# A change to a kernel

A Trainium2 kernel in Tile. Each change is traced through the code before it is run; then its result is given, and at the end why.

## The inputs

From the reference program:

~~~python
D_MODEL = 1024
BATCH = 1
SEQ = 512
DEPTH = 1
DEC_BATCH = 1
DEC_SEQ = 64
PAST_LEN = 256
CHUNK = 64
N_MEM = 256
EPS = 1e-6
HG_HEADS = 8
HG_KD = 128
HG_VD = 128
HG_WIDTH = HG_HEADS * HG_VD
GLA_BLOCK = 16
DF_HEADS = 8
DF_HD = 64
DF_VD = 2 * DF_HD
DF_WIDTH = DF_HEADS * DF_VD
Q_BLOCK = 128
MEM_HEADS = 4
MEM_HD = 256
MEM_WIDTH = MEM_HEADS * MEM_HD
N_BRANCH = 3
BR_WIDTH = HG_WIDTH
COL_SIZES = (HG_HEADS * HG_KD, HG_HEADS * HG_KD, HG_WIDTH, HG_WIDTH,
             DF_HEADS * 2 * DF_HD, DF_HEADS * 2 * DF_HD, DF_WIDTH, DF_WIDTH,
             MEM_WIDTH, MEM_WIDTH, N_BRANCH * D_MODEL)
IN_COLS = sum(COL_SIZES)
kernel_name = 'hgrn2_diffattn_gated_streaming_encoder_step'
_first_inputs = setup_inputs
_narrow_inputs = setup_inputs
~~~

The reference program's inputs, by name, type and shape:

~~~text
x_prompt: float32 [1, 512, 1024]
x_sample: float32 [1, 64, 1024]
mem_prompt: float32 [1, 256, 1024]
cache_diff_k: float32 [1, 1, 256, 8, 2, 64]
cache_diff_v: float32 [1, 1, 256, 8, 128]
cache_mem_k: float32 [1, 1, 256, 4, 256]
cache_mem_v: float32 [1, 1, 256, 4, 256]
state_hgrn: float32 [1, 1, 8, 128, 128]
g_norm: float32 [1, 1024]
w_in: float32 [1, 1024, 13312]
hg_lb_logits: float32 [2, 1024]
g_hg_out: float32 [1, 128]
g_dq: float32 [1, 64]
g_dk: float32 [1, 64]
lam_q1: float32 [1, 64]
lam_k1: float32 [1, 64]
lam_q2: float32 [1, 64]
lam_k2: float32 [1, 64]
g_dsub: float32 [1, 128]
g_mem: float32 [1, 1024]
w_mkv: float32 [1, 1024, 2048]
g_mq: float32 [1, 256]
g_mk: float32 [1, 256]
w_branch: float32 [1, 3, 1024, 1024]
w_out: float32 [1, 1024, 1024]
~~~

## The kernel

This version passes the check below. Parts that the changes do not touch are left out, as marked.

~~~python
from collections import deque
from contextlib import ExitStack
import numpy as np
import concourse.bacc as bacc
import concourse.bass as bass
import concourse.tile as tile
from concourse import mybir
from concourse._compat import with_exitstack
from concourse.bass_utils import run_bass_kernel_spmd
from concourse.masks import make_identity
F32 = mybir.dt.float32
F32R = mybir.dt.float32r
# ... lines 13 to 17 left out
P = 128
D = 1024
NK = D // P
T = 512
TS = 64
TT = T + TS
TH = TT // 2
NT = T // P
# ... lines 26 to 32 left out
CW = 256
NRAW = 3
NUNIT = 8
HQ, HF, HI, ZA, DQ, DK, DV, ZB, MQ, ZM, GR = [1024 * i for i in range(11)]
class Slots:
    def __init__(self):
        self.free, self.pools, self.of, self.n = deque(), [], {}, 0
    def add(self, pool, n):
        for _ in range(n):
            self.free.append(len(self.pools))
            self.pools.append(pool)
    def get(self, dt=F32):
        i = self.free.popleft()
        self.n += 1
        t = self.pools[i].tile([P, SLOT], dt, tag=f"slot{i}", name=f"slot{i}_{self.n}")
        self.of[id(t)] = t, i
        return t
    def put(self, *ts):
        self.free.extend(self.of.pop(id(t))[1] for t in ts)
@with_exitstack
def encoder_step(ctx, tc, ins, outs):
    nc = tc.nc
    ve, se, ge, pe, sy = nc.vector, nc.scalar, nc.gpsimd, nc.tensor, nc.sync
    I = ins
    (y_p, y_s, st_p, st_s, dk_p, dv_p, dk_s, dv_s, mk_p, mv_p) = outs
    def pool(name, bufs, **kw):
        return ctx.enter_context(tc.tile_pool(name=name, bufs=bufs, **kw))
    cst = pool("cst", 1)
    xp = pool("xp", 1)
    raws = pool("raws", NRAW)
# ... lines 63 to 65 left out
    base = pool("base", 1)
    psd = pool("psd", 3, space=PSUM)
    psx = pool("psx", 1, space=PSUM)
    slots = Slots()
    abanks = deque(psx.tile([P, 512], F32, name=f"abank{i}") for i in range(5))
    cnt = [0]
    def nm(s):
        cnt[0] += 1
        return f"{s}_{cnt[0]}"
# ... lines 75 to 78 left out
    def put(*bs):
        abanks.extend(bs)
    def dbank():
        return psd.tile([P, 512], F32, tag="d", name=nm("d"))
    def small(w, tag, parts=P, bufs=2, dt=F32, pool=None):
        return (pool or sm).tile([parts, w], dt, tag=tag, name=nm(tag), bufs=bufs)
    srows = {}
    HS0, HS1 = slice(0, TS), slice(TS, P)
    def sample_rows(key, w=CW, n=2, rows=HS0):
        ts = srows.setdefault(key, [])
        if len(ts) < n:
            ts.append((cst if rows is HS0 else hpool).tile([P, w], F32, name=nm("pad" + key)))
            ge.memset(ts[-1][HS1 if rows is HS0 else HS0, :], 0.0)
        else:
            ts.append(ts.pop(0))
# ... lines 94 to 98 left out
    xh = xp.tile([P, NK, TT], F32R, name="xh")
    xl = xp.tile([P, NK, TT], F32R, name="xl")
    xs2 = xp.tile([P, NK, 2 * TS], F32R, name="xs2")
    NBASE = 32
    NMORE = 15
    slots.add(base, NBASE)
    def rstd(out, ss, n):
        ge.tensor_scalar(out=out, in0=ss, scalar1=1.0 / n, scalar2=EPS, op0=ALU.mult, op1=ALU.add)
# ... lines 107 to 109 left out
    def load_x(t):
        rows = P if t < NT else TS
        src = I["x_prompt"][0, t * P : (t + 1) * P, :] if t < NT else I["x_sample"][0]
        ab = slots.get(), slots.get()
        for i in range(2):
            sy.dma_start(out=ab[i][0:rows, 0:512], in_=src[:, 512 * i : 512 * i + 512])
        xt.append((*ab, rows))
    class Job:
        def __init__(self, src, c0, kind, evac, name, pre=None, lhs=None):
            self.src, self.c0, self.kind, self.evac, self.name, self.pre, self.lhs = src, c0, kind, evac, name, pre, lhs
            self.raw, self.gate, self.last, self.up, self.dst, self.n = [], None, False, False, None, None
    class Unit:
# ... lines 122 to 144 stand in the diff
    def conv_next(limit, now=False):
        if not ops or ops[0][0] >= limit or len(jobs[ops[0][0]].raw) <= ops[0][1]:
            return False
        if len(units) >= NUNIT and not units[-NUNIT].done:
            return False
        ops.popleft()[2](now)
# ... lines 151 to 157 stand in the diff
            u = Unit(width)
            units.append(u)
            j.units.append(u)
# ... lines 161 to 171 stand in the diff
            else:
                later(wait, fhi) if wait else fhi()
                later(wait + 1, flo)
        if j.kind == "T":
            j.readers = [2, 2]
# ... lines 177 to 182 stand in the diff
                for h in range(2):
                    ops.append((i, kh, lambda now, kh=kh, h=h: split(j.raw[kh][:, 2 * h : 2 * h + 2, :], CW, kh, now)))
        else:
            j.readers = [3, 5]
            part = lambda kh, c: j.raw[kh][:, :, c * P : (c + 1) * P]
            sums = {}
            def add(name, a, b, e):
                slot = slots.get()
                v = sums[name] = slot[:, 0:512].rearrange("p (k c) -> p k c", c=P)
                e.tensor_tensor(out=v, in0=a, in1=b, op=ALU.add)
                return slot
            def op_t2(now):
                t1 = add("t1", part(0, 0), part(0, 1), ve)
                t2 = add("t2", sums["t1"], part(1, 1), ve)
                sums["slots"] = t1, t2, add("t3", part(0, 1), part(1, 1), ve)
                for kh in (0, 1, 0, 1):
                    read(kh)
                split(sums["t2"], P, None, now, ve, 1)
            def op_t1(now):
                t4 = add("t4", sums["t2"], part(1, 0), ve)
                slot2 = sums["slots"][1]
                later(2, lambda: slots.put(slot2))
                sums["t4slot"] = t4
                read(1)
                split(sums["t1"], P, None, now, ve, 0, sums["slots"][0])
            ops.append((i, 0, lambda now: split(part(0, 0), P, 0, now, ve)))
            ops.append((i, 1, op_t2))
            ops.append((i, 1, op_t1))
            ops.append((i, 1, lambda now: split(part(1, 0), P, 1, now, ve)))
            ops.append((i, 1, lambda now: split(sums["t3"], P, None, now, ve, 0, sums["slots"][2])))
            ops.append((i, 1, lambda now: split(part(1, 1), P, 1, now, ve)))
            ops.append((i, 1, lambda now: split(sums["t4"], P, None, now, ve, 0, sums["t4slot"])))
    def mms(j):
# ... lines 216 to 221 stand in the diff
                u.done = True
        if j.kind == "S":
            yield from strassen(j, unit)
        elif j.kind == "T":
            hi, lo = j.lhs()
            def group(blk, half, ps, k0, k1):
                sl = slice(half * TH, (half + 1) * TH)
                n = 3 * k0
                for k in range(k0, k1):
                    u = unit(2 * blk + k // 4)
                    for w, x in ((u.hi, hi), (u.hi, lo), (u.lo, hi)):
                        pe.matmul(out=ps[:, 0:TH], lhsT=w[:, k % 4, :], rhs=x(k)[:, sl], start=(n == 0), stop=(n == 23))
                        n += 1
                        if n == 12:
                            u.done = half == 1
                            yield
                if k1 == NK:
                    u.done = half == 1
                    later(1, lambda: j.evac(blk, half, ps[:, 0:TH]))
                yield
            groups = [(blk, half) for blk in range(2) for half in range(2)]
            if j.gate:
                early = [(blk, half, dbank()) for blk, half in groups[0:3]]
                k0 = j.there()
                for g in early:
                    yield from group(*g, 0, k0)
                while len(yT[j.n]) < 8:
                    yield
                j.gate()
                for g in early:
                    yield from group(*g, k0, NK)
# ... lines 253 to 258 stand in the diff
            def prompt(t2):
                ps = dbank()
                for t in range(2):
                    sl = slice((2 * t2 + t) * P, (2 * t2 + t + 1) * P)
                    n = 0
                    for k in range(NK):
                        u = unit(k // 2)
                        for x, w in ((hi, u.hi), (hi, u.lo), (lo, u.hi)):
                            pe.matmul(out=ps[:, t * CW : (t + 1) * CW], lhsT=x(k)[:, sl], rhs=w[:, k % 2, :], start=(n == 0), stop=(n == 23))
                            n += 1
                            if n == 12 or (n == 24 and t == 0):
                                yield
                later(1, lambda: j.evac(t2, ps))
                yield
            def sample():
                ps = dbank()
                n = 0
                for k in range(NK):
                    u = unit(k // 2)
                    for w in (u.hi, u.lo):
                        pe.matmul(out=ps[:, 0:CW], lhsT=st[:, k, :], rhs=w[:, k % 2, :], start=(n == 0), stop=(n == 15))
                        n += 1
                other = small(CW, "lower", P)
                to, of = (HS1, HS0) if j.up else (HS0, HS1)
                later(1, lambda: se.activation(out=other[to], in_=ps[of, 0:CW], func=AF.Copy))
                later(2, lambda: j.evac("s", ps[to, 0:CW], other[to]))
                yield
            if st is not None and j.last:
                yield from sample()
            for t2 in range(ntok // 2):
                yield from prompt(t2)
            if st is not None and not j.last:
                yield from sample()
            done()
    XS = []
    cmb = []
    def operand(name):
# ... lines 296 to 298 left out
        i, kh = int(name[1]) - 1, int(name[2]) - 1
        sl = slice(i * TH, (i + 1) * TH)
        return (lambda k: xh[:, 4 * kh + k, sl]), (lambda k: xl[:, 4 * kh + k, sl])
    def build_XS():
        X = XS[0]
        quarter = lambda x, i, kh, k2: x[:, 4 * kh + 2 * k2 : 4 * kh + 2 * k2 + 2, i * TH : (i + 1) * TH].bitcast(F32)
        def tt(e, out, a, b, op=ALU.subtract):
            e.tensor_tensor(out=out, in0=a, in1=b, op=op)
        for k2 in range(2):
            q = lambda i, kh: tuple(quarter(x, i - 1, kh - 1, k2) for x in (xh, xl))
            (h11, l11), (h12, l12), (h21, l21), (h22, l22) = (q(i, kh) for i, kh in ((1, 1), (1, 2), (2, 1), (2, 2)))
# ... lines 310 to 314 left out
            tt(ve, s1, s1, t, ALU.add)
# ... lines 316 to 322 left out
            tt(ve, s3, s3, t, ALU.add)
# ... lines 324 to 326 left out
            for n, x in enumerate((s1, s2, s3, s4)):
                hi, lo = (X[:, hl, n, 2 * k2 : 2 * k2 + 2, :] for hl in range(2))
                se.activation(out=hi, in_=x, func=AF.Copy)
# ... lines 330 to 337 left out
    def strassen(j, unit):
        if not cmb:
            cmb.extend(slots.get() for _ in range(3))
        a, b, c = [cmb[i][:, odd[0] * TH : (odd[0] + 1) * TH] for i in range(3)]
        odd[0] ^= 1
        add = lambda out, ps, x: ve.tensor_tensor(out=out, in0=ps, in1=x, op=ALU.add)
        def out(blk, half, place):
            return j.dst(blk, half) if j.dst else place
        def neg(blk, half, place, in0, in1):
            to = out(blk, half, place)
            ve.scalar_tensor_tensor(out=to, in0=in0, scalar=-1.0, in1=in1, op0=ALU.mult, op1=ALU.subtract)
            later(1, lambda: j.evac(blk, half, to))
        def pos(blk, half, place, ps, x):
            to = out(blk, half, place)
            add(to, ps, x)
            later(1, lambda: j.evac(blk, half, to))
        copy = lambda to, ps: se.activation(out=to, in_=ps, func=AF.Copy)
        order = (("A11", 0, 1, lambda ps: copy(a, ps)),
                 ("S2", 1, 1, lambda ps: add(a, ps, a)),
                 ("S1", 2, 1, lambda ps: copy(c, ps)),
                 ("A12", 0, 0, lambda ps: j.evac(0, 0, ps)),
                 ("S3", 1, 2, lambda ps: (add(b, ps, a), neg(1, 1, c, c, b))),
                 ("S4", 2, 0, lambda ps: neg(1, 0, a, ps, a)),
                 ("A22", 3, 1, lambda ps: pos(0, 1, b, ps, b)))
        last = (3, 4, 5, 6)
        banks = {}
        for p, (name, bk, first, then) in enumerate(order):
            if first == 1:
                banks[bk] = dbank()[:, 0:TH]
            ps = banks[bk]
            hi, lo = operand(name)
            u = unit(p)
            n = 0
            for k in range(4):
                for w, x in ((u.hi, hi), (u.hi, lo), (u.lo, hi)):
                    stop = n == 11 and (p == last[bk] or (bk == 1 and p == 1))
                    pe.matmul(out=ps, lhsT=w[:, k, :], rhs=x(k), start=bool(first and n == 0), stop=stop, skip_group_check=True)
                    n += 1
            u.done = True
            later(1, lambda ps=ps, then=then: then(ps))
            yield
    def before(job, fn):
        old = job.pre
        def pre():
# ... lines 382 to 384 left out
        job.pre = pre
    active = deque()
    def push(gen, rate):
        active.append([gen, rate, 0.0])
    tick = [0]
    due = {}
    def later(n, fn):
        due.setdefault(tick[0] + n, []).append(fn)
# ... lines 393 to 408 left out
    def run_jobs():
        for i, j in enumerate(jobs):
# ... lines 411 to 425 left out
        sy.dma_start(out=rows[r : r + n, 0:w], in_=ap.rearrange("(a b) -> a b", b=w))
# ... lines 427 to 436 left out
        sy.dma_start(out=rows[36:37, 0:64], in_=I["g_dq"])
        sy.dma_start(out=rows[36:37, 64:128], in_=I["g_dq"])
        sy.dma_start(out=gk_b, in_=I["g_dk"][0].partition_broadcast(P))
# ... lines 440 to 449 left out
        ps = abanks.popleft()
# ... lines 451 to 457 left out
        ve.tensor_tensor(out=mx, in0=l0, in1=l1, op=ALU.max)
        ve.tensor_tensor(out=e0, in0=l0, in1=mx, op=ALU.subtract)
        ve.tensor_tensor(out=e1, in0=l1, in1=mx, op=ALU.subtract)
        se.activation(out=e0, in_=e0, func=AF.Exp)
        se.activation(out=e1, in_=e1, func=AF.Exp)
        ve.tensor_tensor(out=e1, in0=e1, in1=e0, op=ALU.add)
        ve.reciprocal(out=e1, in_=e1)
        ve.tensor_tensor(out=lb, in0=e0, in1=e1, op=ALU.mult)
        ve.tensor_scalar(out=oml, in0=lb, scalar1=-1.0, scalar2=1.0, op0=ALU.mult, op1=ALU.add)
        ve.tensor_scalar(out=ghg, in0=cols[:, 32:33], scalar1=0.5, scalar2=None, op0=ALU.mult)
        ve.tensor_scalar(out=gds, in0=cols[:, 33:34], scalar1=(1.0 - LAM_INIT) * 0.5, scalar2=None, op0=ALU.mult)
        ve.tensor_scalar(out=gmq, in0=cols[:, 34:36], scalar1=1.0 / 16.0, scalar2=None, op0=ALU.mult)
        ve.tensor_scalar(out=gdq, in0=cols[:, 36:37], scalar1=0.125, scalar2=None, op0=ALU.mult)
# ... lines 471 to 473 left out
        ve.tensor_reduce(out=sx, in_=lamv[:, 0::2, :], axis=AX, op=ALU.add)
        se.activation(out=sx, in_=sx, func=AF.Exp)
        ve.tensor_tensor(out=nlam, in0=sx[:, 1:2], in1=sx[:, 0:1], op=ALU.subtract)
        ve.tensor_scalar(out=nlam, in0=nlam, scalar1=-LAM_INIT, scalar2=None, op0=ALU.add)
# ... lines 478 to 494 left out
        ve.tensor_scalar(out=rs[0:rw], in0=ss[0:rw, 0:1], scalar1=ss[0:rw, 1:2], scalar2=EPS, op0=ALU.add, op1=ALU.add)
# ... lines 496 to 499 left out
    def prep_xT(t, between=None):
        a, b, rw = xt[t]
        c0 = t * P
        for i, s in enumerate((a, b)):
# ... lines 504 to 506 left out
            src = ps[:, 0 : 4 * rw].rearrange("p (k c) -> p k c", k=4)
# ... lines 508 to 519 left out
    xN = lambda: ((lambda k: xh[:, k, :]), (lambda k: xl[:, k, :]), xs2, NT)
    w_in = I["w_in"][0].rearrange("(k p) c -> p k c", p=P)
    w_mkv = I["w_mkv"][0].rearrange("(k p) c -> p k c", p=P)
    w_br = [I["w_branch"][0, n].rearrange("(k p) c -> p k c", p=P) for n in range(3)]
    w_out = I["w_out"][0].rearrange("(k p) c -> p k c", p=P)
# ... lines 525 to 567 left out
        se.activation(out=dst, in_=ps, func=AF.Tanh, scale=0.5)
        later(1, lambda: ve.scalar_tensor_tensor(out=dst, in0=dst, scalar=1.0, in1=ps, op0=ALU.add, op1=ALU.mult))
    def gate_jobs(z0, store, kind="S"):
        def evac(blk, half, ps):
            if blk not in store:
                store[blk] = slots.get()
            silu2(store[blk][:, half * TH : (half + 1) * TH], ps)
        return Job(w_in, z0, kind, evac, "z", lhs=xT)
    def nat_evac(store, key, rows=HS0):
        def evac(t2, ps, lower=None):
            if t2 == "s":
                s = sample_rows(key if rows is HS0 else "up" + key, rows=rows)
                ve.tensor_tensor(out=s[rows], in0=ps, in1=lower, op=ALU.add)
                store[key + "s"] = s
            else:
                s = slots.get()
                se.activation(out=s[:, 0:512], in_=ps, func=AF.Copy)
                store[key, t2] = s
        return evac
    def split_slot(x):
        hi, lo = slots.get(F32R), slots.get(F32R)
        def fhi():
            se.activation(out=hi[:, 0:512], in_=x[:, 0:512], func=AF.Copy)
        def flo():
# ... lines 592 to 596 left out
    def finish_heads(n, ob, ons, ohp, j, gcol, z, r0=None):
# ... lines 598 to 602 left out
        src = ob
        if r0 is not None:
            se.activation(out=on[:, 0:512], in_=ob, func=AF.Copy)
            src = on[:, 0:512]
# ... lines 607 to 610 left out
        se.activation(out=sq[:, 0:512], in_=src, func=AF.Square)
        yield
        ve.tensor_reduce(out=ss[:, 0:4], in_=sq[:, 0:512].rearrange("p (a b) -> p a b", a=4), axis=AX, op=ALU.add)
        yield
        se.activation(out=sq[0:TS, 0:P], in_=ons[0:TS], func=AF.Square, accum_out=ss[0:TS, 4:5])
# ... lines 616 to 623 left out
        ve.tensor_tensor(out=o3, in0=src.rearrange("p (a b) -> p a b", a=4), in1=rs[:, 0:4].unsqueeze(2).to_broadcast([P, 4, P]), op=ALU.mult)
        if r0 is None:
            put(ob)
        se.activation(out=ons[0:TS], in_=ons[0:TS], func=AF.Copy, scale=rs[0:TS, 4:5])
# ... lines 628 to 635 left out
        ve.scalar_tensor_tensor(out=tmp[:, 0:T], in0=pt, scalar=gcol, in1=z[:, 0:T], op0=ALU.mult, op1=ALU.mult)
# ... lines 637 to 641 left out
        ve.scalar_tensor_tensor(out=tmp[:, T:TT], in0=pts[:, 0:TS], scalar=gcol, in1=z[:, T:TT], op0=ALU.mult, op1=ALU.mult)
# ... lines 643 to 647 left out
    hpool = hstack.enter_context(tc.tile_pool(name="hgrn", bufs=1))
# ... lines 649 to 689 left out
        lo, up = slice(0, 16), slice(16, 32)
# ... lines 691 to 695 left out
        ve.tensor_tensor_scan(out=F[:, 0:TT], data0=f[:, 0:TT], data1=fsj, initial=0.0, op0=ALU.mult, op1=ALU.max)
        yield
        ve.tensor_tensor_scan(out=R[:, 0:TT][:, ::-1], data0=f[:, 1 : TT + 1][:, ::-1], data1=m16[:, ::-1], initial=0.0, op0=ALU.mult, op1=ALU.max)
# ... lines 699 to 714 left out
        ve.reciprocal(out=R5[:, :, lo], in_=R5[:, :, lo])
        yield
        ve.tensor_tensor_scan(out=X, data0=U[:, 0:36], data1=m8[:, 0, :], initial=0.0, op0=ALU.mult, op1=ALU.max)
        ve.tensor_tensor_scan(out=Y[:, ::-1], data0=U[:, 2:38][:, ::-1], data1=m8[:, 1, :][:, ::-1], initial=0.0, op0=ALU.mult, op1=ALU.max)
# ... lines 719 to 733 left out
        ve.reciprocal(out=F5[:, :, up], in_=F5[:, :, up])
# ... lines 735 to 787 left out
        se.activation(out=kET[:, 0:512], in_=a3, func=AF.Copy)
# ... lines 789 to 793 left out
        se.activation(out=kETs[HS1], in_=a2[HS1, 0:P], func=AF.Copy)
# ... lines 795 to 813 left out
        ve.scalar_tensor_tensor(out=Ss, in0=s0[:, j, :], scalar=Tc[:, 4:5], in1=a5[:, 0:P], op0=ALU.mult, op1=ALU.add)
        se.activation(out=ons[0:TS], in_=a5[0:TS, P : 2 * P], func=AF.Copy)
# ... lines 816 to 822 left out
        sy.dma_start(out=st_p[0, 0, h], in_=S[:, 3 * P : 4 * P])
        sy.dma_start(out=st_s[0, 0, h], in_=Ss)
# ... lines 825 to 828 left out
    def hgrn_jobs(hp):
        A = {"z": {}}
        c0 = hp * CW
# ... lines 832 to 835 left out
        def ev_f(blk, half, ps):
# ... lines 837 to 841 left out
            sl = slice(half * TH, (half + 1) * TH)
# ... lines 843 to 925 left out
    def diff_prep_k(A, hp):
# ... lines 927 to 929 left out
        c0 = hp * CW
        for t2 in range(2):
            sy.dma_start(out=dk_p[0, 0].rearrange("(t p) h c e -> p t (h c e)", p=P)[:, 2 * t2 : 2 * t2 + 2, c0 : c0 + CW],
                         in_=A["k", t2][:, 0:512].rearrange("p (t c) -> p t c", t=2))
        sy.dma_start(out=dk_s[0, 0].rearrange("t h c e -> t (h c e)")[:, c0 : c0 + CW], in_=A["ks"][0:TS])
        A["kready"] = True
        yield
    def diff_pair(hp, A):
        st = {}
# ... lines 939 to 1085 left out
        for j, y0 in ((0, 0), (1, 14)):
            for d, fn in enumerate((build_q, build_k, build_s)):
                todo.setdefault(y0 + 2 * d, []).append((4, fn, (j,)))
            for i in range(NT + 1):
                for rank, (d, fn) in enumerate(((D_VAL, values), (D_TR, transp), (D_COMB, combine), (0, lambda j, i: scores(j, i, 0)),
                                                (1, lambda j, i: scores(j, i, 1)))):
                    todo.setdefault(y0 + 7 + 2 * i + d, []).append((rank, fn, (j, i)))
# ... lines 1093 to 1098 left out
    def diff_cache(hp, A):
        c0 = hp * CW
        ck, cv = A["ck"], A["cv"] = slots.get(), slots.get()
        sy.dma_start(out=ck[:, 0:512].rearrange("p (t c) -> p t c", t=2),
                     in_=I["cache_diff_k"][0, 0].rearrange("(t p) h c e -> p t (h c e)", p=P)[:, :, c0 : c0 + CW])
        sy.dma_start(out=cv[:, 0:512].rearrange("p (t c) -> p t c", t=2),
                     in_=I["cache_diff_v"][0, 0].rearrange("(t p) h e -> p t (h e)", p=P)[:, :, c0 : c0 + CW])
    def diff_jobs(hp):
        A = {"z": {}}
        c0 = hp * CW
        def ev_v(t2, ps, lower=None, base_ev=nat_evac(A, "v")):
            base_ev(t2, ps, lower)
            if t2 == "s":
                sy.dma_start(out=dv_s[0, 0].rearrange("t h e -> t (h e)")[:, c0 : c0 + CW], in_=A["vs"][0:TS])
            else:
                sy.dma_start(out=dv_p[0, 0].rearrange("(t p) h e -> p t (h e)", p=P)[:, 2 * t2 : 2 * t2 + 2, c0 : c0 + CW],
                             in_=A["v", t2][:, 0:512].rearrange("p (t c) -> p t c", t=2))
        jq = Job(w_in, DQ + c0, "N", nat_evac(A, "q"), "dq", lhs=xN)
        jk = Job(w_in, DK + c0, "N", nat_evac(A, "k"), "dk", lhs=xN, pre=lambda: push(diff_prep_q(A), 1.0))
        jv = Job(w_in, DV + c0, "N", ev_v, "dv", lhs=xN, pre=lambda: push(diff_prep_k(A, hp), 1.0))
        jz = gate_jobs(ZB + c0, A["z"])
        return A, [jq, jk, jv, jz]
    mT = {}
    def mem_prep():
        mt = [(slots.get(), slots.get()) for _ in range(2)]
        for t in range(2):
            for s in range(2):
                sy.dma_start(out=mt[t][s][:, 0:512], in_=I["mem_prompt"][0, t * P : (t + 1) * P, s * 512 : (s + 1) * 512])
# ... lines 1127 to 1129 left out
        ssm = small(4, "ssm", bufs=1)
        rsm = small(2, "rsm", bufs=1)
# ... lines 1132 to 1137 left out
        ge.tensor_tensor(out=rsm, in0=ss2[:, :, 0], in1=ss2[:, :, 1], op=ALU.add)
        rstd(rsm, rsm, D)
# ... lines 1140 to 1144 left out
        memx.extend(mt)
        yield
    memx = []
    def mem_transposes():
        mt = memx
        for k2 in range(4):
# ... lines 1151 to 1153 left out
            for kk in range(2):
                k = 2 * k2 + kk
                for t in range(2):
                    pe.transpose(ps[:, kk * CW + t * P : kk * CW + (t + 1) * P], mt[t][k // 4][:, (k % 4) * P : (k % 4 + 1) * P], ident)
            yield
            for kk in range(2):
                k = 2 * k2 + kk
                g = cols[:, 8 + k : 9 + k]
                hi, lo = (mT[hl, k2][:, kk * CW : (kk + 1) * CW] for hl in "hl")
                se.activation(out=hi, in_=ps[:, kk * CW : (kk + 1) * CW], func=AF.Copy, scale=g)
                ve.scalar_tensor_tensor(out=lo, in0=ps[:, kk * CW : (kk + 1) * CW], scalar=g, in1=hi.bitcast(F32), op0=ALU.mult, op1=ALU.subtract)
# ... lines 1165 to 1173 left out
    def mT_load():
        for key, src in mT_d.items():
            x = mT[key] = slots.get(F32R)
            sy.dma_start(out=x[:, 0:512].bitcast(F32), in_=src)
# ... lines 1178 to 1180 left out
    def mem_k_prep(h, mk):
        yield from norm_256([mk], gain=gmk[0][:, 0:256])
        if h == 3:
            slots.put(gmk[0])
        src = mk[:, 0:512].rearrange("p (t c) -> p t c", t=2)
        sy.dma_start(out=mem_d["k"][h], in_=src)
        sy.dma_start(out=mk_p[0, 0].rearrange("(t p) h c -> p t h c", p=P)[:, :, h, :], in_=src)
        slots.put(mk)
        yield
    def mem_jobs_kv(h):
        def ev_k(t2, ps, lower=None):
            mk = slots.get()
            se.activation(out=mk[:, 0:512], in_=ps, func=AF.Copy)
            push(mem_k_prep(h, mk), 1.0)
        def ev_v(t2, ps, lower=None):
            v = slots.get()
            se.activation(out=v[:, 0:512], in_=ps, func=AF.Copy)
            src = v[:, 0:512].rearrange("p (t c) -> p t c", t=2)
            sy.dma_start(out=mem_d["v"][h], in_=src)
            sy.dma_start(out=mv_p[0, 0].rearrange("(t p) h c -> p t h c", p=P)[:, :, h, :], in_=src)
            slots.put(v)
        return [Job(w_mkv, h * CW, "N", ev_k, "mk", lhs=mN), Job(w_mkv, D + h * CW, "N", ev_v, "mv", lhs=mN)]
    def mem_kv(h, A):
# ... lines 1204 to 1209 left out
        ps = yield from bank()
# ... lines 1211 to 1213 left out
        yield
        hi, lo = slots.get(F32R), slots.get(F32R)
        se.activation(out=hi[:, 0:512], in_=ps, func=AF.Copy)
        slots.put(mk)
        yield
        ve.tensor_tensor(out=lo[:, 0:512], in0=ps, in1=hi[:, 0:512].bitcast(F32), op=ALU.subtract)
        put(ps)
        for _ in range(2):
            yield
        A["mkT"] = hi, lo
        yield
# ... lines 1225 to 1242 stand in the diff
            sy.dma_start(out=A["q", t2][:, 0:512].rearrange("p (t c) -> p t c", t=2), in_=mq_d[h][t2])
        A["qs"] = sample_rows("q")
        sy.dma_start(out=A["qs"][0:TS], in_=mq_d[h][2])
        for _ in range(3):
            yield
        ck = slots.get()
        sy.dma_start(out=ck[:, 0:512].rearrange("p (t c) -> p t c", t=2), in_=I["cache_mem_k"][0, 0].rearrange("(t p) h c -> p t h c", p=P)[:, :, h, :])
        yield from norm_256([A["q", 0], A["q", 1]], A["qs"][0:TS])
        yield
        hi, lo = A["qT"] = [slots.get(F32R) for _ in range(2)], [slots.get(F32R) for _ in range(2)]
        for b in range(2):
            pj = yield from bank()
            for t in range(NT):
                pe.transpose(pj[:, t * P : (t + 1) * P], A["q", t // 2][:, (t % 2) * CW + b * P : (t % 2) * CW + (b + 1) * P], ident)
            yield
            se.activation(out=hi[b][:, 0:T], in_=pj, func=AF.Copy, scale=gmq[:, b : b + 1])
# ... lines 1259 to 1262 left out
        ps = yield from bank()
# ... lines 1264 to 1268 left out
        se.activation(out=ckT[:, 0:512], in_=ps, func=AF.Copy)
# ... lines 1270 to 1273 left out
        if not qsT:
            qsT.append(cst.tile([P, 2 * P], F32, name="qsT"))
            ge.memset(qsT[0], 0.0)
        qs = A["qsT"] = qsT[0]
        ps = yield from bank()
# ... lines 1279 to 1281 left out
        for b in range(2):
            se.activation(out=qs[:, b * P : b * P + TS], in_=ps[:, b * P : b * P + TS], func=AF.Copy, scale=gmq[:, b : b + 1])
# ... lines 1284 to 1286 left out
    def mem_head(h, A):
        st = {}
# ... lines 1289 to 1292 left out
        (qh, ql), (kh, kl) = A["qT"], A["mkT"]
        cv = A["cv"] = slots.get()
        sy.dma_start(out=cv[:, 0:512].rearrange("p (t c) -> p t c", t=2), in_=I["cache_mem_v"][0, 0].rearrange("(t p) h c -> p t h c", p=P)[:, :, h, :])
        def scores(i):
            R = P
            sc = yield from bank()
            if i == NT:
                for b in range(2):
                    pe.matmul(out=sc[:, 0:256], lhsT=A["qsT"][:, b * P : (b + 1) * P], rhs=A["ckT"][:, b * 256 : (b + 1) * 256], start=(b == 0), stop=(b == 1))
                qs_read.add(h)
            else:
                n = 0
                for b in range(2):
                    for q, k in ((qh, kh), (qh, kl), (ql, kh)):
                        pe.matmul(out=sc[:, 0:256], lhsT=q[b][:, i * P : (i + 1) * P], rhs=k[:, b * 256 : (b + 1) * 256], start=(n == 0), stop=(n == 5))
                        n += 1
                if i == NT - 1:
                    slots.put(*qh, *ql, kh, kl)
            mx = small(1, "mx1", bufs=4)
            zz = small(1, "zz1", bufs=4)
# ... lines 1313 to 1321 left out
        def normalise(i):
# ... lines 1323 to 1325 left out
            se.activation(out=e[0:R, 0:256], in_=e[0:R, 0:256], func=AF.Copy, scale=zz[0:R])
        def transp(i):
            smp = i == NT
            e = st[i][0]
            if i == 0:
                st["pt"] = []
                for _ in range(2):
                    st["pt"].append((yield from bank()))
# ... lines 1334 to 1338 left out
            def fsmp():
                se.activation(out=e[:, 256 : 256 + 2 * TS].rearrange("p (a b) -> p a b", a=2),
                              in_=ps[:, 0 : 2 * P].rearrange("p (a b) -> p a b", a=2)[:, :, 0:TS], func=AF.Copy)
# ... lines 1342 to 1346 left out
            if i < NT - 1:
                return
            pT = st["pT"] = [(slots.get(F32R), slots.get(F32R)) for _ in range(2)]
            def fhi(t):
                se.activation(out=pT[t][0][:, 0:T], in_=st["pt"][t], func=AF.Copy)
            def flo(t):
                ve.tensor_tensor(out=pT[t][1][:, 0:T], in0=st["pt"][t], in1=pT[t][0][:, 0:T].bitcast(F32), op=ALU.subtract)
                put(st["pt"][t])
            for t in range(2):
                later(1 + t, lambda t=t: fhi(t))
                later(2 + t, lambda t=t: flo(t))
# ... lines 1358 to 1373 left out
        def values_smp():
            os_ = yield from bank()
            e = st[NT][0]
# ... lines 1377 to 1388 left out
        for i in range(NT + 1):
            for rank, (d, fn) in enumerate(((5, transp), (3, normalise), (0, scores))):
                todo.setdefault(2 * i + d, []).append((rank + 1, fn, (i,)))
        todo.setdefault(2 * NT + 7, []).append((0, values_smp, ()))
        for b in range(2):
            todo.setdefault(2 * NT + 7 + b, []).append((0, values, (b,)))
# ... lines 1395 to 1404 left out
    h2 = {}
# ... lines 1406 to 1409 left out
    def h_store(to, b):
        sy.dma_start(out=to[b], in_=h2[b][:, 0:TT])
        slots.put(h2.pop(b))
    def h_load(of, b):
        h2[b] = slots.get()
        sy.dma_start(out=h2[b][:, 0:TT], in_=of[b])
    def g_store(n, b):
        g = gates.pop(b)
        sy.dma_start(out=g_d[n][b], in_=g[:, 0:TT])
# ... lines 1419 to 1421 left out
        sy.dma_start(out=g[:, 0:TT], in_=g_d[n][b])
        return g
    def gated(b):
        g = gates.pop(b)
        ve.scalar_tensor_tensor(out=h2[b][:, 0:TT], in0=g[:, 0:TT], scalar=1.0, in1=h2[b][:, 0:TT], op0=ALU.add, op1=ALU.mult)
        slots.put(g)
        later(1, lambda: h_store(h_d[0], b))
    def gr_jobs(n, kinds="SSSS"):
        out = []
        for c in range(4):
# ... lines 1432 to 1436 left out
            def evac(blk, half, src, c=c, dst=dst):
                b = 2 * c + blk
                sl = slice(half * TH, (half + 1) * TH)
                g = dst(blk, half)
                se.activation(out=g, in_=src, func=AF.Tanh, scale=0.5)
                seen[b] = seen.get(b, 0) + 1
                if n == 0 and seen[b] == 1:
                    h_load(r_d, b)
                if seen[b] == 2:
                    seen.pop(b)
                    later(2, lambda: g_store(n, b) if n else gated(b))
            seen = {}
            j = Job(w_in, GR + n * D + c * CW, kinds[c], evac, f"gr{n}", lhs=xT)
            if kinds[c] == "S":
                j.dst = dst
            out.append(j)
        return out
    def branch_jobs(n):
        out = []
        for c in range(4):
            def evac(blk, half, ps, c=c):
                b = 2 * c + blk
                sl = slice(half * TH, (half + 1) * TH)
                if n == 0:
                    if half == 0:
                        h2[b] = slots.get()
                    se.activation(out=h2[b][:, sl], in_=ps, func=AF.Copy)
                    if half == 1:
                        later(1, lambda: h_store(r_d, b))
                    return
                g = gates[b]
                ve.scalar_tensor_tensor(out=g[:, sl], in0=g[:, sl], scalar=1.0, in1=ps, op0=ALU.add, op1=ALU.mult)
                ve.tensor_tensor(out=h2[b][:, sl], in0=h2[b][:, sl], in1=g[:, sl], op=ALU.add)
                def f1():
                    if n == 1:
                        se.activation(out=xh[:, b, sl], in_=h2[b][:, sl], func=AF.Copy)
                        later(1, f2)
                    if half == 1:
                        slots.put(gates.pop(b))
                        if n == 2:
                            h_store(h_d[2], b)
                def f2():
                    ve.tensor_tensor(out=xl[:, b, sl], in0=h2[b][:, sl], in1=xh[:, b, sl].bitcast(F32), op=ALU.subtract)
                    if half == 1:
                        se.activation(out=xs2[:, b, 0:TS], in_=xh[:, b, T:TT].bitcast(F32), func=AF.Copy)
                        ve.tensor_copy(xs2[:, b, TS : 2 * TS], xl[:, b, T:TT].bitcast(F32))
                        slots.put(h2.pop(b))
                later(1, f1)
            j = Job(w_br[n], c * CW, "T", evac, f"br{n}", lhs=yTT(n))
            j.n = n
            if n:
                def pre(c=c):
# ... lines 1489 to 1493 left out
                    load(2 * c + 1)
                    if c < 3:
                        later(5, lambda: load(2 * c + 2))
                before(j, pre)
            j.there = lambda: y_there(n)
            out.append(j)
        return out
    def y_there(n):
        spare[n] = 4
        while len(yT[n]) < 4:
            weave()
# ... lines 1505 to 1535 stand in the diff
            yield
        yield from gen
    LAST_A, LAST_B = 1.1, 1.25
    seq = []
    late = []
    def push_hgrn(hp, A):
        rate = LAST_A if hp == 3 else 1.0
        push(hgrn(hp, 0, A), rate)
        push(after(12, hgrn(hp, 1, A)), rate)
    for hp in range(4):
        A, js = hgrn_jobs(hp)
        if late:
            before(js[0], late.pop())
        late.append(lambda hp=hp, A=A: push_hgrn(hp, A))
        seq += js
    def y_hurry(n=2):
        hurry[0] = n
    def mem_start():
        gmk.append(slots.get())
        sy.dma_start(out=gmk[0][:, 0:256], in_=I["g_mk"][0].partition_broadcast(P))
    def early_y(n, m=6):
        spare[n] = m
    def end_hgrn():
        while due:
            weave()
# ... lines 1561 to 1567 stand in the diff
    br = branch_jobs(0)
    br[0].gate = end_hgrn
    before(br[1], lambda: push(build_XS(), 1.0))
    before(br[3], lambda: later(4, mT_load))
    seq += br
    kv = [j for h in range(4) for j in mem_jobs_kv(h)]
    gr = gr_jobs(0) + gr_jobs(2) + gr_jobs(1, "SSST")
    before(kv[0], lambda: (y_free(0), mem_start()))
    for c in range(4):
        seq += kv[2 * c : 2 * c + 1] + gr[c : c + 1] + kv[2 * c + 1 : 2 * c + 2]
    MA = [{"z": {}} for h in range(4)]
    zs = [gate_jobs(ZM + h * CW, MA[h]["z"]) for h in range(4)]
# ... lines 1580 to 1588 left out
        before(zs[h], lambda h=h: mem_next(h))
    DA = [diff_jobs(hp) for hp in range(4)]
    DJ = [js for _, js in DA]
# ... lines 1592 to 1595 left out
    def xs_end():
        cmb_free()
        mstack.close()
        slots.add(ctx.enter_context(tc.tile_pool(name="more", bufs=1)), NMORE)
        spare[2] = 5
    for hp in range(4):
        before(DJ[hp][2], lambda hp=hp: diff_cache(hp, DA[hp][0]))
# ... lines 1603 to 1605 left out
        before(j, lambda hp=hp: push_pair(hp))
# ... lines 1607 to 1616 left out
    js = out_jobs()
    js[-1].last = True
    before(js[0], drain)
    before(js[0], lambda: y_free(1))
    seq += js
    jobs.extend(seq)
    for i, j in enumerate(jobs):
        plan(i, j)
    with tc.manual_schedule():
        one, ga, gb = slots.get(), slots.get(), slots.get()
        ve.memset(one[0:1, 0:P], 1.0)
        se.activation(out=one[0:1, 0:P], in_=one[0:1, 0:P], func=AF.Copy)
        for i, g in enumerate((ga, gb)):
            se.dma_start(out=g[0:1, 0:512], in_=I["g_norm"][:, 512 * i : 512 * i + 512])
# ... lines 1631 to 1633 left out
        for t in range(1, NT + 1):
# ... lines 1635 to 1637 left out
        for g in (ga, gb):
            gn.append(abanks.popleft())
# ... lines 1640 to 1679 left out
_INS = ["x_prompt", "x_sample", "mem_prompt", "cache_diff_k", "cache_diff_v", "cache_mem_k", "cache_mem_v", "state_hgrn", "g_norm", "w_in",
        "hg_lb_logits", "g_hg_out", "g_dq", "g_dk", "lam_q1", "lam_k1", "lam_q2", "lam_k2", "g_dsub", "g_mem", "w_mkv", "g_mq", "g_mk",
        "w_branch", "w_out"]
_OUTS = [(1, 512, 1024), (1, 64, 1024), (1, 1, 8, 128, 128), (1, 1, 8, 128, 128), (1, 1, 512, 8, 2, 64), (1, 1, 512, 8, 128),
         (1, 1, 64, 8, 2, 64), (1, 1, 64, 8, 128), (1, 1, 256, 4, 256), (1, 1, 256, 4, 256)]
def kernel(**inputs):
    nc = bacc.Bacc("TRN2", target_bir_lowering=False, num_devices=1)
    arrays, ins = {}, {}
    for name in _INS:
        a = np.ascontiguousarray(inputs[name])
        arrays[f"in_{name}_dram"] = a
        ins[name] = nc.dram_tensor(f"in_{name}_dram", a.shape, mybir.dt.from_np(a.dtype), kind="ExternalInput").ap()
    outs = [nc.dram_tensor(f"out_{i}_dram", s, F32, kind="ExternalOutput").ap() for i, s in enumerate(_OUTS)]
# ... lines 1693 to 1696 left out
~~~

## The check

Each version is built for the chip and then run in the instruction-level simulator with its race detector on. The run must end, and the outputs must be finite and agree with the reference within bounds. A version can fail by a data race, a semaphore race, a deadlock, NaN or inf, wrong values, a read of memory that it has not written, or a refusal by the build. The simulator fills memory that was never written with NaN and refuses most reads of bytes that still belong to an earlier tile. Tile gives a tile its slot at its first write; tiles of one tag take their slots in the order in which the code first writes them, while other ready work may be reordered; a deadlock over slots is found when the kernel is built.

## Change 1, to the kernel above

~~~diff
--- before.py
+++ after.py
@@ -122,23 +122,26 @@
         def __init__(self, width):
             tile = lambda tag: whls.tile([P, 512], F32R, tag=tag, name=nm(tag)).rearrange("p (k c) -> p k c", c=width)
             self.hi, self.lo, self.done = tile("wh"), tile("wl"), False
+            self.made = False
     lo_n = [0]
     LO_GE = 16
     def lo_engine():
         lo_n[0] += 1
         return ge if lo_n[0] % 2 == 0 and lo_n[0] <= LO_GE else ve
     jobs = []
+    parts = []
     halves = []
     units = []
     ops = deque()
     def load_next(limit):
         n = len(halves)
-        i, kh = n // 2, n % 2
-        if i >= min(len(jobs), limit) or (n >= NRAW and halves[n - NRAW][2]):
+        if n >= len(parts) or parts[n][0] >= limit or (n >= NRAW and halves[n - NRAW][2]):
             return False
+        i, kh = parts[n]
         j = jobs[i]
-        r = raws.tile([P, 4, CW], F32, tag="raw", name=nm("raw"))
-        sy.dma_start(out=r, in_=j.src[:, 4 * kh : 4 * kh + 4, j.c0 : j.c0 + CW])
+        nk, w = (2, 2 * CW) if j.kind == "W" else (4, CW)
+        r = raws.tile([P, 4 * CW], F32, tag="raw", name=nm("raw")).rearrange("p (k c) -> p k c", c=w)
+        sy.dma_start(out=r, in_=j.src[:, nk * kh : nk * kh + nk, j.c0 : j.c0 + w])
         j.raw.append(r)
         halves.append([j, kh, j.readers[kh]])
         return True
@@ -151,7 +154,8 @@
         return True
     def plan(i, j):
         j.units = []
-        base = 2 * i
+        base = len(parts)
+        parts.extend((i, q) for q in range(4 if j.kind == "W" else 2))
         def read(kh):
             halves[base + kh][2] -= 1
         def split(src, width, kh, now, eng=None, wait=0, free=None):
@@ -161,11 +165,15 @@
             def fhi():
                 se.activation(out=u.hi, in_=src, func=AF.Copy)
             def flo():
+                if u.made:
+                    return
+                u.made = True
                 (eng or lo_engine()).tensor_tensor(out=u.lo, in0=src, in1=u.hi.bitcast(F32), op=ALU.subtract)
                 if free:
                     slots.put(free)
                 if kh is not None:
                     read(kh) if now else later(1, lambda: read(kh))
+            u.make = flo
             if now:
                 fhi()
                 flo()
@@ -177,6 +185,11 @@
             for blk in range(2):
                 for kh in range(2):
                     ops.append((i, kh, lambda now, blk=blk, kh=kh: split(j.raw[kh][:, :, blk * P : (blk + 1) * P], P, kh, now)))
+        elif j.kind == "W":
+            j.readers = [2] * 4
+            for q in range(4):
+                for kk in range(2):
+                    ops.append((i, q, lambda now, q=q, kk=kk: split(j.raw[q][:, kk : kk + 1, :], 2 * CW, q, now)))
         elif j.kind == "N":
             j.readers = [2, 2]
             for kh in range(2):
@@ -216,6 +229,8 @@
         def unit(n):
             while len(j.units) <= n:
                 assert conv_next(len(jobs)), (j.name, n)
+            if j.kind == "W":
+                j.units[n].make()
             return j.units[n]
         def done():
             for u in j.units:
@@ -253,6 +268,43 @@
                 groups = groups[3:]
             for blk, half in groups:
                 yield from group(blk, half, dbank(), 0, NK)
+            done()
+        elif j.kind == "W":
+            hi, lo, st, ntok = j.lhs()
+            def tile_of(t, last):
+                ps = dbank()
+                n = 0
+                for k in range(NK):
+                    u = unit(k)
+                    for x, w in ((hi, u.hi), (hi, u.lo), (lo, u.hi)):
+                        pe.matmul(out=ps, lhsT=x(k)[:, t * P : (t + 1) * P], rhs=w[:, 0, :], start=(n == 0), stop=(n == 23))
+                        n += 1
+                        if n % 6 == 0 and n < 24:
+                            yield
+                    u.done = last
+                later(1, lambda: j.evac(t, ps))
+                yield
+            def sample(last):
+                ps = dbank()
+                n = 0
+                for k in range(NK):
+                    u = unit(k)
+                    for w in (u.hi, u.lo):
+                        pe.matmul(out=ps, lhsT=st[:, k, :], rhs=w[:, 0, :], start=(n == 0), stop=(n == 15))
+                        n += 1
+                        if n % 6 == 0:
+                            yield
+                    u.done = last
+                other = slots.get()
+                later(1, lambda: se.activation(out=other[HS0, 0:512], in_=ps[HS1], func=AF.Copy))
+                later(2, lambda: (j.evac("s", ps[HS0], other[HS0, 0:512]), slots.put(other)))
+                yield
+            for t in range(ntok):
+                yield from tile_of(t, j.last and t == ntok - 1)
+                if j.last and t == 0:
+                    yield from sample(False)
+            if not j.last:
+                yield from sample(True)
             done()
         else:
             hi, lo, st, ntok = j.lhs()
@@ -1225,18 +1277,20 @@
     qsT = []
     qs_read = set()
     mq_d = [[drams.tile([P, 2, CW], F32, name=f"mq{h}_{t2}") for t2 in range(2)] + [drams.tile([TS, CW], F32, name=f"mqs{h}")] for h in range(4)]
-    def mem_job_q(h):
-        def evac(t2, ps, lower=None):
-            if t2 == "s":
-                s = small(CW, "mqs", TS, pool=hpool)
-                ve.tensor_tensor(out=s, in0=ps, in1=lower, op=ALU.add)
-                sy.dma_start(out=mq_d[h][2], in_=s)
-                return
+    def mem_job_q(h2):
+        def evac(t, ps, lower=None):
             s = slots.get()
-            se.activation(out=s[:, 0:512], in_=ps, func=AF.Copy)
-            sy.dma_start(out=mq_d[h][t2], in_=s[:, 0:512].rearrange("p (t c) -> p t c", t=2))
+            r = P
+            if t == "s":
+                r = TS
+                ve.tensor_tensor(out=s[0:TS, 0:512], in0=ps, in1=lower, op=ALU.add)
+            else:
+                se.activation(out=s[:, 0:512], in_=ps, func=AF.Copy)
+            for n in range(2):
+                to = mq_d[2 * h2 + n]
+                sy.dma_start(out=to[2] if t == "s" else to[t // 2][:, t % 2, :], in_=s[0:r, n * CW : (n + 1) * CW])
             slots.put(s)
-        return Job(w_in, MQ + h * CW, "N", evac, "mq", lhs=xN)
+        return Job(w_in, MQ + h2 * 512, "W", evac, "mq", lhs=xN)
     def mem_q_prep(h, A):
         for t2 in range(2):
             A["q", t2] = slots.get()
@@ -1505,31 +1559,26 @@
         return min(6, len(yT[n]))
     def out_jobs():
         out = []
-        for c in range(4):
-            c0 = c * CW
+        for c0 in (0, 512):
             xr = {}
             def pre(c0=c0, xr=xr):
-                for t2 in range(2):
-                    xr[t2] = slots.get()
-                    sy.dma_start(out=xr[t2][:, 0:512].rearrange("p (t c) -> p t c", t=2),
-                                 in_=I["x_prompt"][0].rearrange("(t p) c -> p t c", p=P)[:, 2 * t2 : 2 * t2 + 2, c0 : c0 + CW])
-                xr["s"] = slots.get()
-                sy.dma_start(out=xr["s"][0:TS, 0:CW], in_=I["x_sample"][0][:, c0 : c0 + CW])
-            def evac(t2, ps, lower=None, c0=c0, xr=xr):
-                x = xr[t2]
-                if t2 == "s":
-                    x = x[0:TS, 0:CW]
+                for t in (*range(NT), "s"):
+                    xr[t] = slots.get()
+                    r, src = (TS, I["x_sample"][0]) if t == "s" else (P, I["x_prompt"][0, t * P : (t + 1) * P, :])
+                    sy.dma_start(out=xr[t][0:r, 0:512], in_=src[:, c0 : c0 + 512])
+            def evac(t, ps, lower=None, c0=c0, xr=xr):
+                x = xr[t]
+                if t == "s":
+                    x = x[0:TS, 0:512]
                     ve.scalar_tensor_tensor(out=x, in0=ps, scalar=0.5, in1=x, op0=ALU.mult, op1=ALU.add)
                     ve.scalar_tensor_tensor(out=x, in0=lower, scalar=0.5, in1=x, op0=ALU.mult, op1=ALU.add)
-                    sy.dma_start(out=y_s[0][:, c0 : c0 + CW], in_=x)
+                    sy.dma_start(out=y_s[0][:, c0 : c0 + 512], in_=x)
                 else:
-                    for t in (slice(0, 1), slice(1, 2)) if c0 == D - CW and t2 else (slice(0, 2),):
-                        sl = slice(t.start * CW, t.stop * CW)
+                    for sl in (slice(0, 256), slice(256, 512)) if c0 and t == NT - 1 else (slice(0, 512),):
                         ve.scalar_tensor_tensor(out=x[:, sl], in0=ps[:, sl], scalar=0.5, in1=x[:, sl], op0=ALU.mult, op1=ALU.add)
-                        sy.dma_start(out=y_p[0].rearrange("(t p) c -> p t c", p=P)[:, 2 * t2 + t.start : 2 * t2 + t.stop, c0 : c0 + CW],
-                                     in_=x[:, sl].rearrange("p (t c) -> p t c", c=CW))
-                slots.put(xr[t2])
-            out.append(Job(w_out, c0, "N", evac, "wo", lhs=xN, pre=pre))
+                        sy.dma_start(out=y_p[0][t * P : (t + 1) * P, c0 + sl.start : c0 + sl.stop], in_=x[:, sl])
+                slots.put(xr[t])
+            out.append(Job(w_out, c0, "W", evac, "wo", lhs=xN, pre=pre))
         return out
     def after(n, gen):
         for _ in range(n):
@@ -1561,7 +1610,7 @@
         hstack.close()
         XS.append(mstack.enter_context(tc.tile_pool(name="sums", bufs=1)).tile([P, 2, 4, 4, TH], F32R, name="XS"))
     mstack = ExitStack()
-    js = [mem_job_q(h) for h in range(4)]
+    js = [mem_job_q(n) for n in range(2)]
     before(js[0], late.pop())
     before(js[0], lambda: early_y(0))
     seq += js
~~~

### Trace

1. Hunks in order.
 - `Unit` gains `made`. `load_next` indexes a list `parts`; a raw tile becomes `[P, 4*CW]` viewed as 4x256 or 2x512 (tag "raw").
 - `plan`: `base = len(parts)`; two parts per job, four for "W". `flo` runs once and is also stored as `u.make`.
 - New kind "W": readers `[2]*4`, eight ops and units of width 512. `unit()` calls `make` for W.
 - New W branch in `mms`: `tile_of` and `sample`, tag "d" banks, one extra slot `other`.
 - `mem_job_q` covers two heads; the "mqs" tile is gone; it writes `mq_d` by head.
 - `out_jobs` becomes two jobs of 512 columns, with five residual slots each; the mem list has two jobs.

2. Raw geometry. `raws.tile([P, 4 * CW]...).rearrange("p (k c) -> p k c", c=w)`: 1024 floats, 4 KiB as before. For W, `nk, w = (2, 512)`, so the view is [P,2,512], and the source is `j.src[:, 2*kh : 2*kh+2, c0 : c0+512]`. Quarter 0 holds k=0,1 and quarter 3 holds k=6,7, for eight in all. The columns run to MQ+1024 or, for w_out, to 1024, in bounds. The other kinds still get [P,4,256].

3. Do `parts` and `halves` stay aligned? `plan` is called for the jobs in order and appends (i,0),(i,1) or (i,0..3); `halves` is appended in the same order, since `load_next` takes `n = len(halves)`. Thus `halves[base + kh]` is the right entry. Each quarter has readers 2, and ops `kk` 0 and 1 each call `split(..., q, now)`, whose `flo` reads once. A second call stops at `if u.made: return`, so the counter cannot go below zero.

4. Is `u.lo` written before the matmul reads it? Eager `flo` is at tick+1, and a W unit made within the current tick would be too early. `if j.kind == "W": j.units[n].make()` emits it first. `fhi` has already been emitted, because these splits have wait 0. Calls go k=0..7, so lo tiles of tag "wl" are first written in creation order. Units of earlier jobs were used by matmuls before this job starts; units of the following job come later. Closed.

5. Can `assert conv_next(len(jobs))` fire?
 - Unit limit: eight units per W job, NUNIT 8. At job n+1's unit 0, `units[-8]` is the previous W job's unit 0. In the mem jobs `sample(True)` sets `u.done = last` for all k; in the last out job `tile_of(3, True)` does. Every unit of a finished job is done.
 - Raw limit: three buffers and four quarters. Quarter 3 needs quarter 0's two reads. Worst case, units 0 and 1 are converted at tick T; `make` schedules `read` for T+1. The yields are at n=6,12,18, after k=1,3,5, so unit 6 is asked for at T+3. Quarter 3 may be loaded from T+1 or T+2.
 - The body of the loop that calls `load_next` (lines 411 to 425) is left out, so its pace is not visible. The printed lines leave room.

6. First trip of `tile_of(0)`: ps [P,512] is one 2 KiB bank, `rhs=w[:, 0, :]` is 512 wide. The Trainium skill gives 512 as the moving limit and one bank as the output limit, so the matmul is legal. n runs 0..23 with start at 0 and stop at 23. No other group shares that bank. The middle trip t=2 reads x columns 256:384; t=3 reads 384:512, all within T=512.

7. `sample`: `st[:, k, :]` is 128 columns: hi sample rows, then lo rows. Rows 0:64 of ps are hi times (hi+lo weights), rows 64:128 lo times the same. `n` reaches 16, start at 0, stop at 15. ScalarE copies `ps[HS1]` to `other[HS0]` at tick+1; at tick+2 the evac adds `ps[HS0]` and `other[HS0, 0:512]`. This is one PSUM input and one SBUF input, as VectorE allows (the Trainium skill says a second PSUM input reads zeros). The old "N" form shifted the same partitions. Only rows 0:64 of `other` are read, and all were written.

8. Does PE wait for an evacuation not yet emitted? Three "d" banks. tile t+3 reuses tile t's bank after at least eight further ticks, while evac comes after 1 or 2. After the second mem job, `br[0]` takes three banks. The third is sample's, first written after groups one and two have each yielded at least once, since `k0` is at least 4 and n reaches 12. Sample's evac at +2 has been emitted by then. In the last job sample sits between tile 0 and tile 1, and its bank returns at tile 3.

9. Mem evac. s rows 0:64 or 0:128, 512 columns all written. `for n in range(2)`: `to = mq_d[2*h2+n]`, columns `n*CW:(n+1)*CW`; head order matches MQ + h2*512. `to[t // 2][:, t % 2, :]` fills tile t: t=0,1 to t2=0, t=2,3 to t2=1. The reader in `mem_q_prep` takes `mq_d[h][t2]` whole: both halves are written. `to[2]` is [64,256], source s[0:64]. Tile orders the DRAM writes and reads. The parameter `h2` hides the dictionary only inside this function, which does not use it.

10. Slots. `get` pops from a deque without waiting, so running out would stop the build. In the mem phase the sample peak is two slots (`other` along with s), while "mqs" leaves `hpool`. In the out phase, five residuals per job replace three, plus `other`; `NMORE` 15 were added and `drain` precedes the first job's matmuls. The full occupancy lies in left-out lines, so no total can be formed. `slots.put(other)` runs after the reading instruction is emitted, and the next tile on that tag waits for it under Tile.

11. Out evac. `xr[t]` is loaded with rows 0:128 or 0:64 over 512 columns before use. For "s", two chained operations in place: 0.5*ps + x, then 0.5*lower + x; both SBUF operands start at partition 0. The store `y_s[0][:, c0:c0+512]` matches. For t=3 of the second job the slices 0:256 and 256:512 store at `c0 + sl.start`. All four tiles of both halves are covered: y_p is complete.

12. Pacing. A mem W job takes 4*4+3 = 19 ticks, two take 38; four old jobs took 4*(8+1) = 36. Work of the hgrn generators that run alongside keeps nearly the same room.

13. Weighing. No printed line yields a wrong operand, a missing write or a reversed order. The riskiest new access is the read of `u.lo` in the tick that makes the unit, closed by `j.units[n].make()`. What remains is the slot count and the loader's pace in unseen lines. The forecast is that this version passes.

Verdict before the run: it passes the check (chance of passing: 82 in 100).

### Result

The version passed the check.

## Why change 1 passed

A near version read memory that it had not written, or went out of bounds:

~~~text
RuntimeError: Attempt to read data for sbuf tensor wl_1469_13789 (id: 2014) accessed memory that's potentially conflicting with
  - wl_1445_13581 (line 123, id: 1985)
~~~

From that version to this one:

~~~diff
--- before.py
+++ after.py
@@ -123,4 +123,5 @@
             tile = lambda tag: whls.tile([P, 512], F32R, tag=tag, name=nm(tag)).rearrange("p (k c) -> p k c", c=width)
             self.hi, self.lo, self.done = tile("wh"), tile("wl"), False
+            self.made = False
     lo_n = [0]
     LO_GE = 16
@@ -165,4 +166,7 @@
                 se.activation(out=u.hi, in_=src, func=AF.Copy)
             def flo():
+                if u.made:
+                    return
+                u.made = True
                 (eng or lo_engine()).tensor_tensor(out=u.lo, in0=src, in1=u.hi.bitcast(F32), op=ALU.subtract)
                 if free:
@@ -170,4 +174,5 @@
                 if kh is not None:
                     read(kh) if now else later(1, lambda: read(kh))
+            u.make = flo
             if now:
                 fhi()
@@ -225,4 +230,6 @@
             while len(j.units) <= n:
                 assert conv_next(len(jobs)), (j.name, n)
+            if j.kind == "W":
+                j.units[n].make()
             return j.units[n]
         def done():
@@ -293,8 +300,8 @@
                 later(2, lambda: (j.evac("s", ps[HS0], other[HS0, 0:512]), slots.put(other)))
                 yield
-            if j.last:
-                yield from sample(False)
             for t in range(ntok):
                 yield from tile_of(t, j.last and t == ntok - 1)
+                if j.last and t == 0:
+                    yield from sample(False)
             if not j.last:
                 yield from sample(True)
~~~

The place most easily broken is the first read of a W unit's `u.lo`. When a unit is converted on demand, `unit()` calls `conv_next(len(jobs))` with `now=False`, so the hi copy is emitted at once but the subtraction waits under `later(wait + 1, flo)`. A matmul with `rhs=w[:, 0, :]` can therefore be emitted in the same tick, ahead of the write of `u.lo`.

`if j.kind == "W": j.units[n].make()` emits that write first, and `u.made` stops the queued call from repeating the subtraction or the `read(kh)`.

The near version lacks those lines and ran `sample(False)` before any tile of the last job. `sample` takes three units in its first tick (k=0..2), against two in `tile_of`. Its message reports a read of `wl_1469_13789` over bytes of `wl_1445_13581`: a "wl" tile read while its slot held an earlier one. Likely the reader is a sample matmul; the message does not name it. Whether `make` without the moved sample, or the reverse, would suffice is not run.

The deciding rule is the stated check: a tile gets its slot at its first write, and most reads of bytes still belonging to an earlier tile are refused. The emission order comes from the code. This pass settles nothing about the chip.

The trace in hindsight. Step 4 decided it: it asked about the late `flo` and closed it with `make`, the line the near version lacked. Step 8 has a false count: "tile t+3 reuses tile t's bank after at least eight further ticks" fails in the last job. There the order is tile 0, sample, tile 1, tile 2, tile 3 over three banks, so tile 0's bank goes to tile 2, after 3 + 4 = 7 further yields. Evacuation at +1 is still earlier, so the conclusion stands. Steps 5 and 10 rested on left-out lines, the loader's pace and the slot total; the pass settles both for this build.

To carry over. When a new job kind converts operands on demand and defers one half of the conversion, check that the deferred write is emitted before the first matmul that reads it, at the largest number of units taken in one tick.
